# A change to a kernel

A Trainium2 kernel in raw Bass. Each change is traced through the code before it is run; then its result is given, and at the end why.

## The inputs

From the reference program:

~~~python
D_MODEL = 2048
BATCH = 1
SEQ = 256
DEPTH = 2
DEC_BATCH = 1
DEC_SEQ = 32
PAST_LEN = 256
CHUNK = 64
N_MIXERS = 2
N_LRU_LAYERS = (DEPTH + 1) // 2
N_POOL_LAYERS = DEPTH // 2
D_RNN = D_MODEL
LRU_HEADS = 8
LRU_BLOCK = D_RNN // LRU_HEADS
CONV_WIDTH = 4
LRU_C = 8.0
POOL_WINDOWS = (2, 4, 8, 16)
POOL_GROUPS = 4
POOL_GROUP_DIM = D_MODEL // POOL_GROUPS
POOL_STATE = max(POOL_WINDOWS) - 1
MOE_GROUPS = 4
MOE_EXPERTS_PER_GROUP = 4
N_EXPERTS = MOE_GROUPS * MOE_EXPERTS_PER_GROUP
MOE_TOP_K = 2
D_EXPERT = 512
DEEPNORM_ALPHA = (2.0 * DEPTH) ** 0.25
DEEPNORM_BETA = (8.0 * DEPTH) ** -0.25
LN_EPS = 1e-5
kernel_name = "hawk_pool_hmoe_stream_step"
F32 = jnp.float32
~~~

The reference program's inputs, by name, type and shape:

~~~text
x_prompt: float32 [1, 256, 2048]
x_sample: float32 [1, 32, 2048]
state_lru_h: float32 [1, 1, 2048]
state_lru_conv: float32 [1, 1, 3, 2048]
state_pool: float32 [1, 1, 15, 2048]
lru_w_in: float32 [1, 2048, 4096]
lru_conv_w: float32 [1, 4, 2048]
lru_conv_b: float32 [1, 2048]
lru_w_a: float32 [1, 8, 256, 256]
lru_b_a: float32 [1, 8, 256]
lru_w_x: float32 [1, 8, 256, 256]
lru_b_x: float32 [1, 8, 256]
lru_lambda: float32 [1, 2048]
lru_w_out: float32 [1, 2048, 2048]
pool_w: float32 [1, 4, 512, 512]
pool_scale: float32 [1, 2048]
ln_g: float32 [2, 2, 2048]
ln_b: float32 [2, 2, 2048]
moe_router_g_w: float32 [2, 2048, 4]
moe_router_g_b: float32 [2, 4]
moe_router_e_w: float32 [2, 2048, 16]
moe_router_e_b: float32 [2, 16]
moe_w_gate_up: float32 [2, 16, 2048, 1024]
moe_w_down: float32 [2, 16, 512, 2048]
~~~

## The kernel

This version passes the check below. Parts that the changes do not touch are left out, as marked.

~~~python
import numpy as np
import concourse.bass as bass
from concourse import mybir
from contextlib import ExitStack
F32 = mybir.dt.float32
F32R = mybir.dt.float32r
I32 = mybir.dt.int32
ALU = mybir.AluOpType
ACT = mybir.ActivationFunctionType
AX = mybir.AxisListType
D = 2048
KD = D // 128
TP, TS = 256, 32
T = TP + TS
# ... lines 15 to 20 left out
NG, NE = 4, 4
FE = 512
KF = FE // 128
W = 96
ES = 64
MORE = (T - 1) // ES
FLAT = NG - 1
WINS = NG + MORE
OUTSIDE = float(1 << 20)
# ... lines 30 to 39 left out
C_POOL = C_MOE0 + NG * PER_WIN
C_MOE1 = C_POOL + NG
# ... lines 42 to 46 left out
PARTS_LRU = HEADS * PARTS_HEAD
XLO_SPLIT = 10
WINDOW_ORDER = [("gu", 0), ("gu", 1), ("dn", 0), ("gu", 2), ("dn", 1), ("gu", 3), ("dn", 2), ("dn", 3)]
CHUNKS_OF = {"gu": 4, "dn": 2}
WINDOW_POS = {we: sum(CHUNKS_OF[k] for k, _ in WINDOW_ORDER[:i]) for i, we in enumerate(WINDOW_ORDER)}
WINDOW_PARTS = [(kind, e, q) for kind, e in WINDOW_ORDER for q in range(CHUNKS_OF[kind] * PARTS_CHUNK)]
GU_END = [(WINDOW_POS["gu", e] + CHUNKS_OF["gu"]) * PARTS_CHUNK for e in range(NE)]
PAIRS = KD // 2
SLOT_GT_AT = PARTS_CHUNK * 4
# ... lines 56 to 63 stand in the diff
IN_BANK = (4, 5, 6, 7, 0, 1, 4, 5)
TAIL_BANK = 6
BACK_BANK = (0, 1, 5, 6, 7, 2, 3, 4)
QB = 32
LAST_OF_BANK = (2, 0, 1)
LAST_CHUNK = {4: (0, (2, 3)), 5: (1, (2, 3)), 6: (2, (2,)), 7: (2, (3,))}
BANK_LEFT = (3, 2, 0)
OUT_STEP = (16, 32)
V_CW, V_CB, V_BA, V_BX, V_LAM, V_LNG, V_LNB, V_SCALE, V_H0, V_CONV0 = 0, 4, 5, 6, 7, 8, 12, 16, 17, 18
TGP = TG + 1
def parts_base(l):
    return PARTS_LRU + PARTS_OUT + l * NG * PARTS_WIN
# ... lines 76 to 81 left out
LRU_LINKS = 28
MOE_LINKS = 7
class SelfOrder:
    def __init__(self, eng, sem):
        self.eng, self.sem, self.n, self.i, self.per = eng, sem, 0, None, 0
    def start(self, i, per):
        self.i, self.per, self.n = i, per, 0
    def __call__(self, ins):
# ... lines 90 to 95 stand in the diff
    ctx = ExitStack()
    with ctx:
        def sb(name, shape, dt=F32):
            return ctx.enter_context(nc.sbuf_tensor(name, shape, dt))
        def sem(name):
            return ctx.enter_context(nc.semaphore(name))
        with nc.sbuf_tensor("ring_lo", [128, NSLOT, SLOT], F32R) as ring_lo:
            pass
# ... lines 104 to 113 left out
        arena = sb("arena", [128, 12 * TGP])
# ... lines 115 to 124 left out
        before = sb("before", [128, 128])
# ... lines 126 to 129 left out
        tok, rank_vals, gate_vals = vals[:, :, 0:2], vals[:, :, 2:2 + NE], vals[:, :, 2 + NE:NV]
        valid = sb("valid", [128, 3, 1])
# ... lines 132 to 138 left out
        sp = [sb(f"sp{i}", [128, KD]) for i in range(4)]
# ... lines 140 to 151 left out
        logit = sb("logit", [128, 3, 20])
        r4 = [sb(f"r4_{i}", [128, 3, 4]) for i in range(5)]
        E1 = sb("E1", [128, 3, 4])
        gate4 = sb("gate4", [128, 3, 4])
        les = sb("les", [128, 3, 4])
        lprod = sb("lprod", [128, 3, 16])
        r1 = [sb(f"r1_{i}", [128, 3, 1]) for i in range(9)]
        gidx = sb("gidx", [128, 4])
        firstw = sb("firstw", [128, 4])
# ... lines 161 to 164 left out
        slotno = sb("slotno", [128, 3, 1])
# ... lines 166 to 177 left out
        def carve(tensor, at, *shape):
            n = int(np.prod(shape))
            v = tensor[:, at:at + n]
            names = " ".join("abc"[:len(shape)])
            kw = {"abc"[i]: s for i, s in enumerate(shape[1:], 1)}
            return v.rearrange(f"p ({names}) -> p {names}", **kw) if len(shape) > 1 else v
        with nc.sbuf_tensor("work", [128, NPART * PART], F32) as work:
            pass
        whi = sb("whi", [128, NPART, PART], F32R)
        with nc.sbuf_tensor("xsel", [128, KD * NE * ES], F32) as xsel_f:
            pass
        operands = sb("operands", [128, KD * T], F32R)
        yhi = carve(operands, 0, KD, T)
        xsel = carve(xsel_f, 0, KD, NE * ES)
        up = carve(work, 0, FE)
        act = carve(work, FE, 2, KF * W)
        sel = carve(work, 1280, NE, ES)
        spread_to = carve(work, 1536, NE, W)
        slot_iota = carve(work, 1920, WINS * W)
        slot_gate = carve(work, 2688, WINS * NE)
        slot_rank = carve(work, 2720, (WINS + 1) * NE)
        slot_tok = carve(work, 2756, WINS, 2)
        slot_f = carve(work, 2772, 2, WINS)
        members = carve(work, 2788, 3, NG + NG * NE)
# ... lines 202 to 207 stand in the diff
        prow = carve(sqm, 0, 3, 128)
        xTf = xT[:, :, :].rearrange("p k t -> p (k t)")
        ln_row = [xTf[0:W, i * D:(i + 1) * D] for i in range(2)]
        res_row = [ln_row, [arena[0:W, FE:FE + D], xtok[0:W, 2, :]]]
        wg_row = arena[0:2 * KD, 0:512].rearrange("k (p g) -> k p g", g=4)
        we_row = arena[0:2 * KD, 512:2560].rearrange("k (p g) -> k p g", g=16)
        pstrow = arena[0:120, 2560:2816].rearrange("r (a p) -> r a p", a=2)
        prow_out = arena[0:PT, 0:D]
        UC, GG, GS, TR, TX, AA = [carve(arena, i * 2 * TGP, 2, TGP)[:, :, 0:TG] for i in range(6)]
        UC_all = carve(arena, 0, 2, TGP)
        UC_lo, UC_hi = [carve(uc_split, i * 2 * TGP, 2, TGP) for i in (3, 5)]
        gates_hi = gate_hi[:, KD * T:KD * T + 1024]
        TL = carve(sqm, 0, 2, TG)
        sq_last = [sqm[:, 0:T], sqm[:, T:2 * T], uext[:, 0, 0:T], uext[:, 1, 0:T]]
        sq_of = {0: [arena[:, i * T:(i + 1) * T] for i in range(KD - 4)] + sq_last, 2: sq_last * (KD // 4)}
        xtf = xtok[:, :, :].rearrange("p i d -> p (i d)")
        yT = carve(xtf, 0, KD, T)
        PX = PW + TP + PW + TS
        pext, pa, pb = [carve(xsel_f, i * 4 * PX, 4, PX) for i in range(3)]
        pdiff = [carve(work, 0, 4, T), carve(arena, D, 4, T)]
# ... lines 228 to 236 left out
        derived = sem("derived")
        lam_exp = sem("lam_exp")
        vself = sem("vself")
# ... lines 240 to 266 left out
        ex_in = sem("ex_in")
        ex_out = sem("ex_out")
        oh_ready = sem("oh_ready")
# ... lines 270 to 324 left out
        def _(eng):
# ... lines 326 to 382 left out
            def window_loads(l, group, seq, base, first=False):
# ... lines 384 to 386 left out
                for kind, e in WINDOW_ORDER:
                    for c in range(CHUNKS_OF[kind]):
# ... lines 389 to 393 left out
                        elif first and l == 1 and p >= NSLOT - NG:
                            eng.wait_ge(chunks_done, HEADS + (p - 1))
                        else:
                            last = p - NSLOT + (NG if first and l == 1 else 0)
# ... lines 398 to 403 left out
            for l, base in enumerate((C_MOE0, C_MOE1)):
                if l == 1:
                    for g in range(NG):
# ... lines 407 to 412 left out
                for w in range(1, NG):
                    window_loads(l, w, w if l == 0 else w + extra, base)
                eng.wait_ge(route_ready[l], 1)
                n_win = eng.value_load(route_i[0:1, l, 0:1], min_val=NG, max_val=NG + MORE)
                with eng.If(n_win > NG):
                    with eng.Fori(NG, n_win) as w:
                        g = eng.value_load(route_i[0:1, l, bass.ds(w - (NG - 1), 1)], min_val=0, max_val=NG - 1)
# ... lines 420 to 422 left out
                if l == 0:
                    extra = eng.snap(n_win - NG)
# ... lines 425 to 432 left out
        def _(eng):
# ... lines 434 to 440 left out
            eng.affine_select(out=before[:, :], in_=before[:, :], compare_op=ALU.is_gt, fill=0.0, base=0,
                              pattern=[[1, 128]], channel_multiplier=-1).then_inc(consts, 1)
            eng.iota(iota_i[:, :], pattern=[[1, 128]], base=0, channel_multiplier=0).then_inc(consts, 1)
            eng.iota(tok_i[:, :], pattern=[[128, 3]], base=0, channel_multiplier=1).then_inc(consts, 1)
            def moe(l):
# ... lines 446 to 476 left out
                n_win = eng.value_load(route_i[0:1, l, 0:1], min_val=NG, max_val=NG + MORE)
# ... lines 478 to 491 left out
        def _(eng):
            for l in two:
                eng.dma_start(arena[l * KD:(l + 1) * KD, 0:512],
                              A["moe_router_g_w"][l].rearrange("(k p) g -> k (p g)", p=128)).then_inc(wr_in, 16)
                eng.dma_start(arena[l * KD:(l + 1) * KD, 512:2560],
# ... lines 497 to 513 left out
            def evacuate_rows(which, part):
                for n in part:
# ... lines 516 to 518 left out
                    eng.activation(xtok[0:m, i, q * 512:(q + 1) * 512], ps[0:m, ROW_BANK[n % 6], :], ACT.Identity,
                                   scale=trstd[0:m, i:i + 1], bias=tnmr[0:m, i:i + 1]).then_inc(tr_act[which], 1)
# ... lines 521 to 562 left out
            def gelu_tanh(h):
                eng.wait_ge(gin_ready, h + 1)
                eng.activation(GG[:, :, 0:T], GS[:, :, 0:T], ACT.Tanh, scale=0.7978845608028654)\
                   .then_inc(gtanh_ready, 1)
            for h in range(HEADS):
                if h == 1:
# ... lines 569 to 572 left out
                    for t0, m in TILES:
                        eng.dma_start(n_rows[t0:t0 + m, :].rearrange("t (a c) -> t a c", c=256),
                                      place[0:m, 0:256].unsqueeze(1).to_broadcast([m, D // 256, 256])).then_inc(back_in, 16)
# ... lines 576 to 581 left out
                    eng.activation(uext[:, b, TP + 2 * (CW - 1):UX], ps[:, b, TP:T], ACT.Copy)\
                       .then_inc(u_copied, 1)
                for p in range(8, 12):
                    high_part(h * PARTS_HEAD + p)
                    if p == 8:
                        n = 3 * h + 2
                        eng.wait_ge(ring_ready[slot_of(n)], ready_at(n))
                        eng.wait_ge(chunks_done, h)
                        eng.activation(gates_hi, ring_at(n)[:, 0:1024], ACT.Copy).then_inc(gates_hi_ready, 1)
# ... lines 591 to 599 stand in the diff
                if h < HEADS - 1:
                    gelu_tanh(h)
                eng.wait_ge(chunks_done, h + 1)
                for b in range(2):
                    blk = h * 2 + b
                    eng.activation(TR[:, b, :], ps[:, 4 + b, 0:TG], ACT.Tanh, scale=0.5,
                                   bias=half_ba[:, bass.ds(blk, 1)])
                    last = eng.activation(TX[:, b, :], ps[:, 6 + b, 0:TG], ACT.Tanh, scale=0.5,
# ... lines 608 to 610 left out
                for b in range(2):
                    blk = h * 2 + b
                    c = c_lam[:, bass.ds(blk, 1)]
                    eng.activation(AA[:, b, :], TR[:, b, :], ACT.Exp, scale=c, bias=c)
                    last = eng.activation(TL[:, b, :], TR[:, b, :], ACT.Tanh, scale=c, bias=c)
# ... lines 616 to 619 left out
                eng.activation(TL[:, :, :], TL[:, :, :], ACT.Sqrt, scale=-1.0, bias=tiny[:, 0:1])\
# ... lines 621 to 640 left out
            def moe(l):
# ... lines 642 to 652 left out
                eng.wait_ge(ex_in, 2 * l + 1)
                eng.activation(r4[1][:, :, :], r4[0][:, :, :], ACT.Exp).then_inc(ex_out, 1)
                eng.wait_ge(ex_in, 2 * l + 2)
                eng.activation(r1[3][:, :, :], r1[2][:, :, :], ACT.Exp).then_inc(ex_out, 1)
# ... lines 657 to 666 left out
                for dst, name in zip(res_row[l][l:], ("ln_g", "ln_b")[l:]):
                    eng.dma_start(dst, A[name][l, 0:1, :].to_broadcast([W, D])).then_inc(ln_row_in, 16)
                if l == 1:
                    for i, name in enumerate(("ln_g", "ln_b")):
                        eng.dma_start(ln_row[i], A[name][1, 1:2, :].to_broadcast([W, D])).then_inc(ln_row_in, 16)
                base = C_MOE0 if l == 0 else C_MOE1
                def even_rows(w, q):
                    eng.wait_ge(rows_turned[l], w * PAIRS + (q + 1))
                    for b in range(2):
                        k = 2 * q + b
                        last = eng.activation(xsel[:, k, :], ps[:, 6, b * 256:(b + 1) * 256], ACT.Identity,
                                              scale=affine_of[:, l, 0, k:k + 1], bias=affine_of[:, l, 1, k:k + 1])
# ... lines 679 to 687 left out
                def normalise(done, done_sem):
                    if l == 0:
                        eng.wait_ge(znorm_ready[l], done)
                        eng.activation(ZS, ZS, ACT.Identity, scale=zr[0:W, :], bias=zn[0:W, :]).then_inc(done_sem, 1)
                def window(w, first=False, own=False, ahead=False):
# ... lines 693 to 705 left out
                    eng.activation(spread_to[0:ES, :, :], ps[0:ES, 7, 0:NE * W].rearrange("p (e s) -> p e s", e=NE),
                                   ACT.Copy).then_inc(act_ready[l], 1)
                    for e in range(NE):
                        eng.wait_ge(parts_used, seq * PARTS_WIN + (parts0 + GU_END[e]))
                        eng.activation(th[0:ES, :], ps[0:ES, e % 2, :], ACT.Tanh, scale=0.5)
                        eng.activation(up[0:ES, :], ps[ES:2 * ES, e % 2, :], ACT.Copy).then_inc(th_ready[l], 1)
                        eng.wait_ge(act_turned[l], w * (NE + 1) + (e + 2))
                        eng.activation(act[:, e % 2, :], ps[:, 6 + e % 2, 0:KF * W], ACT.Copy).then_inc(act_ready[l], 1)
                        if e == 0 and first and l == 1:
                            eng.wait_ge(slots_full, 3 * l + 3)
                            eng.dma_start(res_row[1][0], A["ln_g"][1, 0:1, :].to_broadcast([W, D])).then_inc(ln_row_in, 16)
                    if ahead:
# ... lines 718 to 721 left out
                for w in range(FLAT):
                    window(w, first=w == 0, ahead=w < FLAT - 1)
                eng.wait_ge(route_ready[l], 1)
                n_win = eng.value_load(route_i[0:1, l, 0:1], min_val=NG, max_val=NG + MORE)
# ... lines 726 to 730 left out
                if l == 0:
                    act_extra.append(eng.snap(n_win - NG))
                    eng.wait_ge(znorm_ready[0], n_win)
                    for q in range(2):
                        c = slice(q * 512, (q + 1) * 512)
                        eng.activation(ZS[:, c], ZS[:, c], ACT.Identity, scale=zr[0:W, :], bias=zn[0:W, :])\
                           .then_inc(rows_last[0], 1)
                    for k in range(0, KD, 2):
                        eng.wait_ge(back_turned, k + 1)
                        g, b = (V_LNG + 1) * KD + k, (V_LNB + 1) * KD + k
                        eng.activation(xT[:, k, :], ps[:, BACK_BANK[k % 8], 0:T], ACT.Identity, scale=prmT[:, g:g + 1],
# ... lines 742 to 759 left out
        def _(eng):
# ... lines 761 to 895 left out
            for i in range(N_OUT):
# ... lines 897 to 899 left out
                if i == 1:
                    eng.wait_ge(router_ready, 1)
                    for l in two:
                        for a in range(2):
                            last = mm(ps[:, 5, 32 + (2 * l + a) * 20:32 + (2 * l + a + 1) * 20],
                                      scol[:, l, a:a + 1].to_broadcast([20, 128]), ident[0:20, 0:20], start=True, stop=True)
# ... lines 906 to 927 left out
            def moe(l):
# ... lines 929 to 933 left out
                eng.wait_ge(oh_ready, 2 * l + 1)
                m = NG + NG * NE
                for i in range(3):
                    for j in range(i + 1):
                        last = mm(ps[:, 4, i * m:(i + 1) * m], (before if j == i else ones)[:, :], members[:, j, :],
# ... lines 939 to 945 left out
                def slots(at, wins, m, c0):
                    for w in wins:
                        for i in range(3):
                            last = mm(ps[0:W, 5, at + w * m:at + (w + 1) * m], P[:, i, w * W:(w + 1) * W],
# ... lines 950 to 969 left out
                def window(w, first=False, own=False, ahead=False):
                    seq = w if l == 0 else w + pe_extra[0]
                    def turn_spread():
                        for e in range(NE):
                            last = nc.tensor.transpose(ps[0:ES, 7, e * W:(e + 1) * W], sel[0:W, e, :], ident[0:W, 0:W])
                        last.then_inc(act_turned[l], 1)
                    def turn_act(e):
                        eng.wait_ge(gated[l], w * NE + (e + 1))
                        eng.wait_ge(act_ready[l], w * (NE + 1) + 1)
                        for f in range(KF):
                            last = mm(ps[:, 6 + e % 2, f * W:(f + 1) * W], th[0:ES, :].rearrange("s (c p j) -> s c j p", c=2, j=2)[:, f // 2, f % 2, :],
                                      spread_to[0:ES, e, :], start=True, stop=True)
                        last.then_inc(act_turned[l], 1)
                    for i, (kind, e, q) in enumerate(WINDOW_PARTS):
                        n = base + i // PARTS_CHUNK
                        if first and i == FIRST_GATES_AT:
                            eng.wait_ge(gate_ready, l + 1)
                            slots(16, range(1), NE, 2 + NE)
                        if first and i == OVER_AT:
                            eng.wait_ge(oh_ready, 2 * l + 2)
                            for a in range(3):
                                for j in range(a + 1):
                                    mm(ps[:, 4, a * NG:(a + 1) * NG], (before if j == a else ones)[:, :],
                                       r4[4][:, j, :], start=(j == 0), stop=(j == a))
                            for j in range(3):
                                last = mm(ps[:, 4, 3 * NG:4 * NG], ones[:, :], r4[4][:, j, :],
# ... lines 996 to 1009 left out
                        if ahead and i in NEXT_AT:
# ... lines 1011 to 1019 left out
                        if kind == "gu":
# ... lines 1021 to 1023 left out
                            for half in range(2):
                                last = mm(ps[half * ES:(half + 1) * ES, e % 2, :], xsel[:, k, e * ES:(e + 1) * ES],
                                          wt[:, half * 512:(half + 1) * 512], start=(k == 0), stop=(k == KD - 1),
                                          tile_position=(0, half * ES))
# ... lines 1028 to 1048 left out
                for w in range(FLAT):
                    window(w, first=w == 0, ahead=w < FLAT - 1)
                eng.wait_ge(route_ready[l], 1)
                n_win = eng.value_load(route_i[0:1, l, 0:1], min_val=NG, max_val=NG + MORE)
                with eng.Fori(FLAT, n_win) as w:
                    window(w, own=True)
                if l == 0:
                    pe_extra.append(eng.snap(n_win - NG))
# ... lines 1057 to 1086 left out
            for g in range(NG):
# ... lines 1088 to 1106 left out
            sum_blocks(2, NG - 1)
# ... lines 1108 to 1110 left out
        def _(eng):
            V = nc.vector
            link = SelfOrder(eng, vself)
            TS_, TT_, STT = V.tensor_scalar, V.tensor_tensor, V.scalar_tensor_tensor
            marks = []
            def signal(s, n=1):
                marks.append(0)
                c = len(marks)
                V.memset(mark[0:1, c:c + 1], 0.0).then_inc(s, n)
# ... lines 1120 to 1125 left out
            V.memset(valid[:, 0:2, :], 1.0)
            link(V.memset(valid[:, 2, :], 0.0))
            link(V.memset(valid[0:32, 2, :], 1.0))
# ... lines 1129 to 1138 left out
            TS_(firstw[:, :], iota_f[:, 0:4], -1.0, 4.0, ALU.mult, ALU.add)
            link(TS_(rcount[:, :], iota_f[:, 0:16], 1.0, None, ALU.add))
            link(V.reciprocal(rcount[:, :], rcount[:, :]))
            signal(uext_free, 1)
            signal(gelu_done, 1)
            signal(head_done, 1)
            for l in two:
                signal(z_done[l], 4)
                signal(vrow[l], 5)
                signal(kept[l], 1)
                signal(rows_ready[l], 2)
                signal(dst_ready[l], 2)
            signal(vaff[1], 2)
            signal(parts_used, NPART)
            signal(u_copied, 2)
            signal(ri_read, 1)
# ... lines 1155 to 1159 left out
            def low_part(p):
# ... lines 1161 to 1163 left out
                TT_(lo_at(n, at), ring_at(n)[:, at * PART:(at + 1) * PART],
                    whi[:, p % NPART, :].bitcast(F32), ALU.subtract).then_inc(lo_ready, 1)
            def low_of_x(k0, k1, t0, t1):
                for a, b in ((k0, min(k1, XLO_SPLIT)), (max(k0, XLO_SPLIT), k1)):
                    if a < b:
# ... lines 1169 to 1171 left out
                        ins = TT_(o, xT[:, a:b, t0:t1], yhi[:, a:b, t0:t1].bitcast(F32), ALU.subtract)
                return ins
            for q in range(4):
                eng.wait_ge(xs_hi, q + 1)
                ins = low_of_x(4 * q, 4 * q + 4, 0, TP)
                ins.then_inc(xs_lo, 1)
                low_part(q)
                if q == 0:
                    eng.wait_ge(xs_tail_hi, 1)
                    ins = low_of_x(0, KD, TP, T)
                    ins.then_inc(xs_tail_lo, 1)
            def decay_rates():
                eng.wait_ge(init_cp, 4)
                lam = prmT[:, V_LAM * KD:(V_LAM + 1) * KD]
                STT(sp[0][:, :], lam, -1.0, lam, ALU.mult, ALU.max).then_inc(derived, 1)
                TS_(half_ba[:, :], prmT[:, V_BA * KD:(V_BA + 1) * KD], 0.5, None, ALU.mult)
                TS_(half_bx[:, :], prmT[:, V_BX * KD:(V_BX + 1) * KD], 0.5, None, ALU.mult)
                eng.wait_ge(lam_exp, 1)
                link(TS_(sp[2][:, :], sp[1][:, :], 2.0, None, ALU.add))
                link(V.reciprocal(sp[2][:, :], sp[2][:, :]))
                link(TT_(sp[1][:, :], sp[1][:, :], sp[2][:, :], ALU.mult))
                link(TT_(sp[2][:, :], sp[1][:, :], sp[1][:, :], ALU.mult))
                link(TS_(sp[3][:, :], sp[2][:, :], 1.0 / 15, None, ALU.mult))
                for q in (13, 11, 9, 7, 5, 3):
                    link(STT(sp[3][:, :], sp[3][:, :], 1.0 / q, sp[2][:, :], ALU.add, ALU.mult))
                link(STT(sp[3][:, :], sp[3][:, :], 1.0, sp[1][:, :], ALU.add, ALU.mult))
                link(TS_(sp[2][:, :], lam, -1.0, 0.0, ALU.mult, ALU.max))
                link(STT(sp[3][:, :], sp[3][:, :], 2.0, sp[2][:, :], ALU.mult, ALU.add))
                TS_(c_lam[:, :], sp[3][:, :], -4.0, None, ALU.mult).then_inc(derived, 1)
                eng.wait_ge(derived, 2)
# ... lines 1202 to 1205 left out
            def low_of_y(q):
# ... lines 1207 to 1210 left out
                TT_(ylo[:, 4 * q:4 * q + 4, :], yT[:, 4 * q:4 * q + 4, :], yhi[:, 4 * q:4 * q + 4, :].bitcast(F32),
                    ALU.subtract).then_inc(ylo_ready, 1)
            def gelu_product(h):
                eng.wait_ge(gtanh_ready, h + 1)
                STT(GG[:, :, 0:T], GG[:, :, 0:T], 1.0, ps[:, 2:4, 0:T], ALU.add, ALU.mult).then_inc(gelu_done, 1)
            for h in range(HEADS):
# ... lines 1217 to 1227 left out
                for b in range(2):
                    lk(TS_(UC[:, b, :], uext[:, b, 0:TG], prm(V_CW, b), prm(V_CB, b), ALU.mult, ALU.add))
                    for k in range(1, CW):
                        i = STT(UC[:, b, :], uext[:, b, k:k + TG], prm(V_CW + k, b), UC[:, b, :], ALU.mult, ALU.add)
# ... lines 1232 to 1237 left out
                V.tensor_copy(cst[:, bass.ds(h * 2, 2), 3:6], uext[:, :, UX - 3:UX]).then_inc(uext_free, 1)
                for p in range(8, 12):
                    low_part(h * PARTS_HEAD + p)
                    if p == 8:
                        eng.wait_ge(gates_hi_ready, h + 1)
                        TT_(lo_at(3 * h + 2, 0), ring_at(3 * h + 2)[:, 0:1024], gates_hi.bitcast(F32), ALU.subtract)\
                            .then_inc(gates_split, 1)
                    if p == 9:
# ... lines 1246 to 1253 stand in the diff
                lk(TS_(GS[:, :, 0:T], GS[:, :, 0:T], 0.044715, 1.0, ALU.mult, ALU.add))
                TT_(GS[:, :, 0:T], GS[:, :, 0:T], ps[:, 2:4, 0:T], ALU.mult).then_inc(gin_ready, 1)
                if h < HEADS - 1:
                    gelu_product(h)
                else:
                    low_of_y(1)
                    low_of_y(2)
                eng.wait_ge(decay_ready, h + 1)
                square = GS if h < HEADS - 1 else uext[:, :, 0:TG]
                lk(TT_(square[:, :, :], AA[:, :, :], AA[:, :, :], ALU.mult))
                STT(TL[:, :, :], square[:, :, :], 1.0, TL[:, :, :], ALU.add, ALU.mult).then_inc(q_ready, 1)
                lk(STT(TX[:, :, :], TX[:, :, :], 1.0, UC[:, :, :], ALU.add, ALU.mult))
# ... lines 1266 to 1268 left out
                lk(STT(TX[:, :, :], TX[:, :, :], 0.5, TL[:, :, :], ALU.mult, ALU.mult))
# ... lines 1270 to 1279 left out
                STT(yT[:, bass.ds(h * 2, 2), 0:TP], GG[:, :, 0:TP], 0.5, TR[:, :, 0:TP], ALU.mult, ALU.mult)
                STT(yT[:, bass.ds(h * 2, 2), TP:T], GG[:, :, TP:T], 0.5, TR[:, :, TG - TS:TG], ALU.mult, ALU.mult)\
                    .then_inc(head_done, 1)
                lk.check()
            def out_add(i):
                eng.wait_ge(parts_used, NPART + PARTS_LRU + (i + 1) * PARTS_CHUNK)
                for b in range(2):
                    k = 2 * i + b
                    STT(z[:, k, :], xT[:, k, :], ALPHA, ps[:, k % 4, 0:T], ALU.mult, ALU.add).then_inc(z_ready[0], 1)
# ... lines 1289 to 1295 left out
            for part in range(NPART, PARTS_OUT):
# ... lines 1297 to 1299 left out
                if part == NPART + 1:
                    keep_state(HEADS - 1)
                    for l in two:
                        gain = prmT[:, (V_LNG + 2 * l) * KD:(V_LNG + 2 * l + 1) * KD]
                        ins = TT_(wrT[:, l, :, :], wrT[:, l, :, :], gain.unsqueeze(1).to_broadcast([128, 20, KD]), ALU.mult)
                    eng.wait_ge(router_sums, 2)
                    V.tensor_copy(srow[:, :, :, :], ps[:, 5, 32:112].rearrange("p (l a j) -> p l a j", l=2, a=2)).then_inc(router_ready, 1)
                    signal(cst_done, 1)
# ... lines 1308 to 1311 left out
            def layer_norm(n):
# ... lines 1313 to 1315 left out
                link(V.memset(logit[:, :, :], 0.0))
# ... lines 1317 to 1323 left out
                link(STT(tvar, tmsq, EPS, tvar, ALU.add, ALU.subtract))
                TS_(tvar, tvar, EPS * 0.5, None, ALU.max).then_inc(var_ready[n], 1)
                eng.wait_ge(std_ready[n], 1)
                link(V.reciprocal(trstd, trstd))
                STT(tnmr, tnmr, -1.0, trstd, ALU.mult, ALU.mult).then_inc(cols_ready, 1)
                eng.wait_ge(cols_ready, l + 1)
                for i in range(3):
                    ins = STT(shift_of[:, i, :], srow[:, l, 0, :], tnmr[:, i:i + 1], srow[:, l, 1, :], ALU.mult, ALU.add)
                link(ins)
                eng.wait_ge(lg_done, l + 1)
                for i, (t0, m) in enumerate(TILES):
                    ins = STT(logit[0:m, i, :], ps[0:m, 6, i * 32:i * 32 + 20], trstd[0:m, i:i + 1], shift_of[0:m, i, :],
                              ALU.mult, ALU.add)
# ... lines 1337 to 1396 stand in the diff
                    link(V.tensor_copy(n_g[:, :], ps[:, 4, 3 * NG:4 * NG]))
                    link(TT_(gw[:, :, :], over_g[:, :, :], ps[:, 4, 0:3 * NG].rearrange("p (i g) -> p i g", i=3), ALU.mult))
                    link(V.tensor_reduce(slot[:, :, 0], gw[:, :, :], AX.X, ALU.add))
                    link(TS_(more[:, :], n_g[:, :], 0.0, None, ALU.is_gt))
                    link(TS_(block[:, :, :], slot[:, :, :], float(ES), None, ALU.is_ge))
                    for m in range(1, MORE):
                        link(STT(more[:, :], n_g[:, :], float(m * ES), more[:, :], ALU.is_gt, ALU.add))
                        if m > 1:
                            link(STT(block[:, :, :], slot[:, :, :], float(m * ES), block[:, :, :], ALU.is_ge, ALU.add))
                    link(STT(slot[:, :, :], block[:, :, :], -float(ES), slot[:, :, :], ALU.mult, ALU.add))
                    link(V.memset(mbase[:, :], 0.0))
                    for g in range(1, NG):
                        link(TT_(mbase[:, g:g + 1], mbase[:, g - 1:g], more[:, g - 1:g], ALU.add))
                    link(TT_(gw[:, :, :], over_g[:, :, :], mbase[:, :].unsqueeze(1).to_broadcast([128, 3, 4]), ALU.mult))
                    link(V.tensor_reduce(first[:, :, 0], gw[:, :, :], AX.X, ALU.add))
                    link(STT(first[:, :, :], first[:, :, :], float(NG), block[:, :, :], ALU.add, ALU.add))
                    link(TS_(slot[:, :, :], slot[:, :, :], 1.0, None, ALU.add))
                    link(STT(first[:, :, :], first[:, :, :], float(W), slot[:, :, :], ALU.mult, ALU.add))
                    link(TT_(first[:, :, :], first[:, :, :], over[:, :, :], ALU.mult))
                    link(TT_(slotno[:, :, :], slotno[:, :, :], first[:, :, :], ALU.add))
                    link(TT_(slot[:, :, :], slot[:, :, :], over[:, :, :], ALU.mult))
                    link(TT_(rank_vals, rank_vals, bc(fit[:, :, :], 4), ALU.mult))
                    link(TT_(rank_vals, rank_vals, bc(slot[:, :, :], 4), ALU.add))
                link(V.memset(slot_rank[:, WINS * NE:], 0.0))
# ... lines 1421 to 1427 stand in the diff
                    link(V.tensor_reduce(r1[5][:, :, 0], r4[1][:, :, :], AX.X, ALU.add))
                    eng.wait_ge(ex_out, 2 * l + 2)
                    link(STT(r1[6][:, :, :], r1[3][:, :, :], 1.0, r1[5][:, :, :], ALU.add, ALU.mult))
                    link(V.reciprocal(r1[6][:, :, :], r1[6][:, :, :]))
                    link(TT_(r1[7][:, :, :], r1[6][:, :, :], r1[3][:, :, :], ALU.mult))
                    link(TT_(gate4[:, :, :], gate4[:, :, :], bc(r1[7][:, :, :], 4), ALU.mult))
                    link(TT_(E1[:, :, :], E1[:, :, :], bc(r1[6][:, :, :], 4), ALU.mult))
                    TT_(gate_vals[:, :, :], gate4[:, :, :], E1[:, :, :], ALU.add).then_inc(gate_ready, 1)
                def more_windows():
                    link(V.memset(route_f[:, :], 0.0))
                    link(V.tensor_reduce(route_f[:, 0:1], more[:, :], AX.X, ALU.add))
                    link(TS_(route_f[:, 0:1], route_f[:, 0:1], float(NG), None, ALU.add))
                    link(TT_(more[:, :], more[:, :], mbase[:, :], ALU.add))
                def route(x):
                    link(TS_(t4[:, :], mbase[:, :], float(x), None, ALU.is_le))
                    link(TT_(t4[:, :], t4[:, :], gidx[:, :], ALU.mult))
                    link(STT(t4[:, :], more[:, :], float(x), t4[:, :], ALU.is_gt, ALU.mult))
                    link(V.tensor_reduce(route_f[:, 1 + x:2 + x], t4[:, :], AX.X, ALU.add))
# ... lines 1446 to 1449 left out
                def places():
# ... lines 1451 to 1453 left out
                    link(TS_(f[0], held, -OUTSIDE, OUTSIDE, ALU.mult, ALU.add))
# ... lines 1455 to 1458 left out
                    else:
                        link(STT(f[0], tk, float(TP), held, ALU.is_ge, ALU.subtract))
                        link(TS_(f[1], tk, float(TP), -OUTSIDE, ALU.is_ge, ALU.mult))
                        link(STT(f[0], f[0], OUTSIDE, tk, ALU.mult, ALU.add))
                        link(TT_(f[1], f[1], tk, ALU.add))
                        link(TS_(f[0], f[0], OUTSIDE, None, ALU.add))
                        link(TS_(f[1], f[1], OUTSIDE - TP, None, ALU.add))
# ... lines 1466 to 1468 left out
                def put_to(done):
                    for i in range(1 + l):
                        ins = V.tensor_copy(dst_now[0:W, i:i + 1], slot_dst[0:W, i, bass.ds(done - 1, 1)])
                    ins.then_inc(dst_ready[l], 1)
                def odd_rows(w, q):
                    eng.wait_ge(rows_turned[l], w * PAIRS + (q + 1))
                    for b in range(2):
                        k = 2 * q + b
                        ins = TS_(xsel[:, k, :], ps[:, 7, b * 256:(b + 1) * 256], affine_of[:, l, 0, k:k + 1],
                                  affine_of[:, l, 1, k:k + 1], ALU.mult, ALU.add)
                    ins.then_inc(xsel_odd[l], 1)
                def choose(lk, ranks):
                    lk(TS_(rslot[0:W, :], ranks, -1.0, None, ALU.add))
                    TT_(sel[0:W, :, :], iota_f[0:W, 0:ES].unsqueeze(1).to_broadcast([W, NE, ES]),
                        rslot[0:W, :].unsqueeze(2).to_broadcast([W, NE, ES]), ALU.is_equal).then_inc(sel_ready[l], 1)
# ... lines 1484 to 1491 left out
                def row_var(done):
# ... lines 1493 to 1496 left out
                    TS_(zr[0:W, :], zmv[0:W, 1:2], EPS, None, ALU.add).then_inc(zvar_ready[l], 1)
                def row_scale(done):
# ... lines 1499 to 1501 left out
                    if l == 0:
                        STT(zn[0:W, :], zmv[0:W, 0:1], -1.0, zr[0:W, :], ALU.mult, ALU.mult).then_inc(znorm_ready[l], 1)
                def row_affine(h):
                    c = slice(h * 1024, (h + 1) * 1024)
                    STT(ZS[:, c], ZS[:, c], zmv[0:W, 0:1], ln_row[0][:, c], ALU.subtract, ALU.mult).then_inc(vaff[l], 1)
                def row_finish(done, h, done_sem):
                    c = slice(h * 1024, (h + 1) * 1024)
                    eng.wait_ge(vaff[l], done * 2 + (h + 1))
                    ins = STT(ZS[:, c], ZS[:, c], zr[0:W, :], ln_row[1][:, c], ALU.mult, ALU.add)
                    if h == 1:
                        ins.then_inc(done_sem, 1)
                def window(w, first=False, own=False, ahead=False):
# ... lines 1514 to 1516 left out
                    if first:
                        eng.wait_ge(slots_full, 3 * l + 2)
                        lk(TS_(gslot[0:W, :], ps[0:W, 5, 16:16 + NE], 0.5, None, ALU.mult))
# ... lines 1520 to 1526 left out
                    TT_(sel[0:W, :, :], sel[0:W, :, :], gslot[0:W, :].unsqueeze(2).to_broadcast([W, NE, ES]), ALU.mult)\
                        .then_inc(sel_ready[l], 1)
                    if first:
                        overflow()
                        if l == 0:
                            for a in range(WINS):
                                ins = TS_(slot_iota[:, a * W:(a + 1) * W], iota_f[:, 0:W], float(a * W), None, ALU.add)
                            link(ins)
# ... lines 1535 to 1552 left out
                    for e in range(NE):
                        eng.wait_ge(th_ready[l], w * NE + (e + 1))
                        lk(STT(th[0:ES, :], th[0:ES, :], 1.0, ps[0:ES, e % 2, :], ALU.add, ALU.mult))
                        TT_(th[0:ES, :], th[0:ES, :], up[0:ES, :], ALU.mult).then_inc(gated[l], 1)
                        if e == 0:
                            if first:
                                eng.wait_ge(slots_full, 3 * l + 3)
                                link(TS_(slot_gate[0:W, :].rearrange("p (w e) -> p w e", e=NE), placed[:, :, 2 + NE:NV], 0.5,
# ... lines 1561 to 1563 left out
                                signal(vgate[l], 1)
                                places()
                                fetch_from(w + 1)
                                signal(vgate[l], 1)
# ... lines 1568 to 1570 left out
                        if e == 1:
                            eng.wait_ge(ln_row_in, 32 + 64 * l)
                            if not first:
                                eng.wait_ge(rows_out[l], w * OUT_STEP[l])
                            lk(STT(ZS, XS, ALPHA, res_row[l][0], ALU.mult, ALU.mult))
                            STT(ZS, res_row[l][1], ALPHA, ZS, ALU.mult, ALU.add).then_inc(kept[l], 1)
                        if e == 0:
                            eng.wait_ge(act_turned[l], w * (NE + 1) + 1)
                            choose(lk, slot_rank[0:W, bass.ds((w + 1) * NE, NE)])
                    if ahead:
                        for q in range(1, PAIRS, 2):
# ... lines 1582 to 1589 stand in the diff
                choose(link, ps[0:W, 5, 2:2 + NE])
                gates()
                for q in range(1, PAIRS, 2):
                    odd_rows(0, q)
                for w in range(FLAT):
                    window(w, first=w == 0, ahead=w < FLAT - 1)
                eng.wait_ge(route_ready[l], 1)
                n_win = eng.value_load(route_i[0:1, l, 0:1], min_val=NG, max_val=NG + MORE)
                with eng.Fori(FLAT, n_win) as w:
# ... lines 1599 to 1601 left out
                if l == 0:
# ... lines 1603 to 1605 left out
                    for t0, m in TILES:
                        TS_(place[0:W, t0:t0 + m], iota_f[0:W, 0:m], float(t0), slot_f[0:W, 0, bass.ds(n_win - 1, 1)],
                            ALU.add, ALU.is_equal)
# ... lines 1609 to 1622 left out
                else:
                    eng.wait_ge(znorm_ready[0], n_win)
                    for q in range(2, 4):
                        c = slice(q * 512, (q + 1) * 512)
                        TS_(ZS[:, c], ZS[:, c], zr[0:W, :], zn[0:W, :], ALU.mult, ALU.add).then_inc(z_done[0], 1)
                    dve_extra.append(eng.snap(n_win - NG))
            def pool_add(g):
                eng.wait_ge(pst_full, g + 1)
                link(TS_(z[:, 4 * g:4 * g + 4, :], xT[:, 4 * g:4 * g + 4, :], ALPHA, None, ALU.mult))
                eng.wait_ge(chunks_done, HEADS + g + 1)
                for b in range(4):
                    k = 4 * g + b
                    c = V_SCALE * KD + k
                    STT(z[:, k, :], ps[:, b, 0:T], prmT[:, c:c + 1], z[:, k, :], ALU.mult, ALU.add)\
# ... lines 1637 to 1641 left out
            def pool_prepare(g):
# ... lines 1643 to 1658 left out
                STT(pd[:, :, 0:TP], src[:, :, PW:Ls], 1.0 / win, xT[:, blk, 0:TP], ALU.mult, ALU.subtract)
                link(STT(pd[:, :, TP:T], src[:, :, Ls + PW:PX], 1.0 / win, xT[:, blk, TP:T], ALU.mult, ALU.subtract))
                rc = rcount[:, 0:win - 1].unsqueeze(1).to_broadcast([128, 4, win - 1])
                link(TT_(src[:, :, PW:PW + win - 1], src[:, :, PW:PW + win - 1], rc, ALU.mult))
                TT_(pd[:, :, 0:win - 1], src[:, :, PW:PW + win - 1], xT[:, blk, 0:win - 1], ALU.subtract)\
                    .then_inc(pool_diff, 1)
                eng.wait_ge(pool_diff, g + 1)
            for k in range(1, KD, 2):
                eng.wait_ge(back_turned, k + 1)
                g, b = (V_LNG + 1) * KD + k, (V_LNB + 1) * KD + k
                TS_(xT[:, k, :], ps[:, BACK_BANK[k % 8], 0:T], prmT[:, g:g + 1], prmT[:, b:b + 1], ALU.mult, ALU.add).then_inc(x_odd, 1)
# ... lines 1670 to 1675 left out
            for g in range(1, NG):
                pool_prepare(g)
                pool_add(g - 1)
            pool_add(NG - 1)
# ... lines 1680 to 1697 left out
~~~

## The check

Each version is built for the chip and then run in the instruction-level simulator with its race detector on. The run must end, and the outputs must be finite and agree with the reference within bounds. A version can fail by a data race, a semaphore race, a deadlock, NaN or inf, wrong values, a read of memory that it has not written, or a refusal by the build. The simulator fills memory that was never written with NaN and refuses most reads of bytes that still belong to an earlier tile.

## Change 1, to the kernel above

~~~diff
--- before.py
+++ after.py
@@ -56,8 +56,8 @@
 TURN_ACT_AT = {GU_END[0] + 6: 0, **{GU_END[e] + 4: e for e in range(1, NE)}}
 NEXT_AT = {GU_END[NE - 1] + 6 + q: q for q in range(PAIRS)}
 OWN_AT = {0: (0, 1), **{2 * q - 2: (q,) for q in range(2, PAIRS)}}
-FIRST_GATES_AT = 1
-OVER_AT = 3
+FIRST_GATES_AT = 5
+OVER_AT = 7
 PLACES_AT = 24
 NV = 2 + 2 * NE
 ROW_BANK = (0, 1, 2, 3, 7, 5)
@@ -90,6 +90,9 @@
         self.n += 1
         ins.then_inc(self.sem, 1)
         self.eng.wait_ge(self.sem, self.n if self.i is None else self.i * self.per + self.n)
+    def also(self, ins):
+        self.n += 1
+        ins.then_inc(self.sem, 1)
     def check(self):
         assert self.n == self.per, (self.n, self.per)
 def encoder_step(nc, A, O):
@@ -202,6 +205,9 @@
         rslot = carve(work, 2848, NE)
         last_block = carve(work, 3584, 512)
         Gh = members[:, :, 0:NG]
+        best, second, masked = [carve(arena, 2816 + i * 60, 15, 4) for i in range(3)]
+        top, runner, first_at = [carve(arena, 2996 + i * 15, 15) for i in range(3)]
+        pair = carve(arena, 3044, 3, 16)
         th = carve(arena, 0, FE)
         P = carve(arena, FE, 3, WINS * W)
         XS, ZS = xtok[0:W, 0, :], xtok[0:W, 1, :]
@@ -591,9 +597,9 @@
                     if p == 9:
                         eng.wait_ge(uc_ready, h + 1)
                         eng.activation(UC_hi[:, :, :], UC_all[:, :, :], ACT.Copy).then_inc(uc_hi_ready, 1)
-                        if h == 0:
-                            eng.wait_ge(derived, 1)
-                            eng.activation(sp[1][:, :], sp[0][:, :], ACT.Exp, scale=-1.0).then_inc(lam_exp, 1)
+                if h == 0:
+                    eng.wait_ge(derived, 1)
+                    eng.activation(sp[1][:, :], sp[0][:, :], ACT.Exp, scale=-1.0).then_inc(lam_exp, 1)
                 eng.wait_ge(parts_used, NPART + (h + 1) * PARTS_HEAD)
                 eng.wait_ge(head_done, h + 1)
                 eng.activation(GS[:, :, 0:T], ps[:, 2:4, 0:T], ACT.Square).then_inc(gsq_ready, 1)
@@ -1246,8 +1252,8 @@
                         eng.wait_ge(uc_hi_ready, h + 1)
                         TT_(UC_lo[:, :, :], UC_all[:, :, :], UC_hi[:, :, :].bitcast(F32), ALU.subtract)\
                             .then_inc(uc_split_ready, 1)
-                        if h == 0:
-                            decay_rates()
+                if h == 0:
+                    decay_rates()
                 if h == HEADS - 1:
                     low_of_y(0)
                 eng.wait_ge(gsq_ready, h + 1)
@@ -1337,60 +1343,57 @@
                 link(ins)
             def bc(v, n):
                 return v.to_broadcast([128, 3, n])
-            def first_max(out, v, m, tmp, tmp1):
-                link(V.tensor_reduce(m[:, :, 0], v[:, :, :], AX.X, ALU.max))
-                link(TT_(tmp[:, :, :], v[:, :, :], bc(m[:, :, :], 4), ALU.is_equal))
-                fw = firstw[:, :].unsqueeze(1).to_broadcast([128, 3, 4])
-                link(TT_(tmp[:, :, :], tmp[:, :, :], fw, ALU.mult))
-                link(V.tensor_reduce(tmp1[:, :, 0], tmp[:, :, :], AX.X, ALU.max))
-                link(TT_(out[:, :, :], tmp[:, :, :], bc(tmp1[:, :, :], 4), ALU.is_equal))
+            def first_max(out, v, m):
+                link(V.tensor_reduce(m, v, AX.X, ALU.max))
+                link(TT_(out, v, m.unsqueeze(2).to_broadcast([128, 15, 4]), ALU.is_equal))
+                link(TT_(out, out, firstw[:, :].unsqueeze(1).to_broadcast([128, 15, 4]), ALU.mult))
+                link(V.tensor_reduce(first_at, out, AX.X, ALU.max))
+                link(TT_(out, out, first_at.unsqueeze(2).to_broadcast([128, 15, 4]), ALU.is_equal))
             def moe(l):
                 lg = logit[:, :, 0:4]
-                link(V.tensor_reduce(r1[0][:, :, 0], lg, AX.X, ALU.max))
-                TT_(r4[0][:, :, :], lg, bc(r1[0][:, :, :], 4), ALU.subtract).then_inc(ex_in, 1)
-                link(TT_(r4[2][:, :, :], lg, bc(r1[0][:, :, :], 4), ALU.is_equal))
-                fw = firstw[:, :].unsqueeze(1).to_broadcast([128, 3, 4])
-                link(TT_(r4[2][:, :, :], r4[2][:, :, :], fw, ALU.mult))
-                link(V.tensor_reduce(r1[1][:, :, 0], r4[2][:, :, :], AX.X, ALU.max))
-                link(TT_(Gh, r4[2][:, :, :], bc(r1[1][:, :, :], 4), ALU.is_equal))
-                link(TT_(Gh, Gh, bc(valid[:, :, :], 4), ALU.mult))
-                for i in range(3):
-                    o = lprod[:, i, :].rearrange("p (g j) -> p g j", g=4)
-                    ins = TT_(o, logit[:, i, 4:20].rearrange("p (g j) -> p g j", g=4),
-                              Gh[:, i, :].unsqueeze(2).to_broadcast([128, 4, 4]), ALU.mult)
-                link(ins)
-                link(V.tensor_reduce(les[:, :, :], lprod[:, :, :].rearrange("p i (g j) -> p i j g", g=4), AX.X, ALU.add))
-                first_max(E1, les, r1[0], r4[2], r1[1])
-                link(STT(les[:, :, :], E1[:, :, :], -1e30, les[:, :, :], ALU.mult, ALU.add))
-                first_max(gate4, les, r1[4], r4[2], r1[1])
-                TT_(r1[2][:, :, :], r1[4][:, :, :], r1[0][:, :, :], ALU.subtract).then_inc(ex_in, 1)
-                link(TT_(les[:, :, :], E1[:, :, :], gate4[:, :, :], ALU.add))
+                groups = logit[:, :, :].rearrange("p i (g j) -> p (i g) j", j=4)
+                of_tile = "p (i g) j -> p i g j"
+                tops = top.rearrange("p (i g) -> p i g", i=3)
+                first_max(best, groups, top)
+                TT_(r4[0][:, :, :], lg, tops[:, :, 0:1].to_broadcast([128, 3, 4]), ALU.subtract).then_inc(ex_in, 1)
+                link.also(TT_(Gh, best.rearrange(of_tile, i=3)[:, :, 0, :], bc(valid[:, :, :], 4), ALU.mult))
+                link(STT(masked, best, -1e30, groups, ALU.mult, ALU.add))
+                first_max(second, masked, runner)
+                link(TT_(masked, best, second, ALU.add))
                 for i in range(3):
                     ins = TT_(members[:, i, NG:].rearrange("p (g j) -> p g j", g=4),
-                              Gh[:, i, :].unsqueeze(2).to_broadcast([128, 4, 4]),
-                              les[:, i, :].unsqueeze(1).to_broadcast([128, 4, 4]), ALU.mult)
+                              Gh[:, i, :].unsqueeze(2).to_broadcast([128, 4, 4]), masked[:, 5 * i + 1:5 * i + 5, :], ALU.mult)
                 ins.then_inc(oh_ready, 1)
-                gw, rank, over_g = r4[2], r4[3], r4[4]
+                gw, over_g = r4[2], r4[4]
+                pos, most, over, fit, both_fit, at_slot = r1[0], r1[1], r1[4], r1[8], r1[7], r1[6]
+                link.also(TT_(runner, runner, top, ALU.subtract))
                 link(TT_(gw[:, :, :], Gh, gidx[:, :].unsqueeze(1).to_broadcast([128, 3, 4]), ALU.mult))
-                link(V.tensor_reduce(slotno[:, :, 0], gw[:, :, :], AX.X, ALU.add))
+                link.also(V.tensor_reduce(slotno[:, :, 0], gw[:, :, :], AX.X, ALU.add))
+                link(TT_(r4[3][:, :, :], runner.rearrange("p (i g) -> p i g", i=3)[:, :, 1:5], Gh, ALU.mult))
+                link.also(TS_(slotno[:, :, :], slotno[:, :, :], float(W), None, ALU.mult))
+                V.tensor_reduce(r1[2][:, :, 0], r4[3][:, :, :], AX.X, ALU.add).then_inc(ex_in, 1)
                 eng.wait_ge(cnt_done, 2 * l + 1)
                 ahead = ps[:, 4, 0:3 * (NG + NG * NE)].rearrange("p (i m) -> p i m", i=3)
-                pos, most, over, fit = r1[0], r1[1], r1[4], r1[8]
                 for i in range(3):
-                    TT_(lprod[:, i, :].rearrange("p (g j) -> p g j", g=4), ahead[:, i, NG:].rearrange("p (g j) -> p g j", g=4),
-                        Gh[:, i, :].unsqueeze(2).to_broadcast([128, 4, 4]), ALU.mult)
+                    link.also(STT(lprod[:, i, :], ahead[:, i, NG:], 1.0, members[:, i, NG:], ALU.add, ALU.mult))
                 link(TT_(gw[:, :, :], Gh, ahead[:, :, 0:NG], ALU.mult))
-                link(V.tensor_reduce(pos[:, :, 0], gw[:, :, :], AX.X, ALU.add))
-                link(V.tensor_reduce(rank[:, :, :], lprod[:, :, :].rearrange("p i (g j) -> p i j g", g=4), AX.X, ALU.add))
-                link(STT(rank_vals, rank[:, :, :], 1.0, les[:, :, :], ALU.add, ALU.mult))
+                link.also(V.tensor_reduce(pos[:, :, 0], gw[:, :, :], AX.X, ALU.add))
+                link(V.tensor_reduce(rank_vals, lprod[:, :, :].rearrange("p i (g j) -> p i j g", g=4), AX.X, ALU.add))
+                link.also(TT_(at_slot[:, :, :], slotno[:, :, :], pos[:, :, :], ALU.add))
                 link(V.tensor_reduce(most[:, :, 0], rank_vals, AX.X, ALU.max))
-                link(TS_(most[:, :, :], most[:, :, :], float(ES), None, ALU.is_gt))
-                link(STT(over[:, :, :], pos[:, :, :], float(W), most[:, :, :], ALU.is_ge, ALU.max))
-                link(TT_(over[:, :, :], over[:, :, :], valid[:, :, :], ALU.mult))
-                link(TT_(fit[:, :, :], valid[:, :, :], over[:, :, :], ALU.subtract))
-                link(STT(slotno[:, :, :], slotno[:, :, :], float(W), pos[:, :, :], ALU.mult, ALU.add))
-                link(STT(slotno[:, :, :], slotno[:, :, :], 1.0, fit[:, :, :], ALU.add, ALU.mult))
-                link(TS_(slotno[:, :, :], slotno[:, :, :], -1.0, None, ALU.add))
+                link(STT(both_fit[:, :, :], most[:, :, :], float(ES), valid[:, :, :], ALU.is_le, ALU.mult))
+                link(STT(fit[:, :, :], pos[:, :, :], float(W), both_fit[:, :, :], ALU.is_lt, ALU.mult))
+                def settle():
+                    link.also(STT(slotno[:, :, :], at_slot[:, :, :], 1.0, fit[:, :, :], ALU.add, ALU.mult))
+                    link(TT_(over[:, :, :], valid[:, :, :], fit[:, :, :], ALU.subtract))
+                    link.also(TS_(slotno[:, :, :], slotno[:, :, :], -1.0, None, ALU.add))
+                    TT_(over_g[:, :, :], Gh, bc(over[:, :, :], 4), ALU.mult).then_inc(oh_ready, 1)
+                    for i in range(3):
+                        link.also(TT_(pair[:, i, :].rearrange("p (g j) -> p g j", g=4), best[:, 5 * i + 1:5 * i + 5, :],
+                                      Gh[:, i, :].unsqueeze(2).to_broadcast([128, 4, 4]), ALU.mult))
+                    link(V.tensor_reduce(les[:, :, :], members[:, :, NG:].rearrange("p i (g j) -> p i j g", g=4), AX.X, ALU.add))
+                    link(V.tensor_reduce(E1[:, :, :], pair.rearrange("p i (g j) -> p i j g", g=4), AX.X, ALU.add))
+                    link(TT_(gate4[:, :, :], les[:, :, :], E1[:, :, :], ALU.subtract))
                 def overflow():
                     eng.wait_ge(cnt_done, 2 * l + 2)
                     block, first, slot = r1[1], r1[7], r1[0]
@@ -1421,7 +1424,10 @@
                 def one_hot(w0, w1):
                     for i in range(3):
                         iota = iota_f[:, 0:W] if w1 == 1 else slot_iota[:, w0 * W:w1 * W]
-                        ins = TS_(P[:, i, w0 * W:w1 * W], iota, slotno[:, i, :], None, ALU.is_equal)
+                        if w1 == 1:
+                            ins = TS_(P[:, i, 0:W], iota, at_slot[:, i, :], fit[:, i, :], ALU.is_equal, ALU.mult)
+                        else:
+                            ins = TS_(P[:, i, w0 * W:w1 * W], iota, slotno[:, i, :], None, ALU.is_equal)
                     ins.then_inc(P_ready, 1)
                 def gates():
                     eng.wait_ge(ex_out, 2 * l + 1)
@@ -1582,8 +1588,7 @@
                             odd_rows(w + 1, q)
                     lk.check()
                 one_hot(0, 1)
-                link(TT_(over_g[:, :, :], Gh, bc(over[:, :, :], 4), ALU.mult))
-                signal(oh_ready, 1)
+                settle()
                 eng.wait_ge(slots_full, 3 * l + 1)
                 link(TS_(zn[0:W, :], ps[0:W, 5, 1:2], -OUTSIDE, OUTSIDE, ALU.mult, ALU.add))
                 TT_(src_now[0:W, :], zn[0:W, :], ps[0:W, 5, 0:1], ALU.add).then_inc(src_ready[l], 1)
~~~

### Trace

1. The hunks, in order.
 - `FIRST_GATES_AT` 1→5 and `OVER_AT` 3→7: PE order in the first window, banks 5 and 4, `gate_ready`, `oh_ready`, `slots_full`, `cnt_done`.
 - `SelfOrder.also`: increments `vself` and `n` without a wait.
 - New arena views `best`, `second`, `masked`, `top`, `runner`, `first_at`, `pair`.
 - ScalarE's `lam_exp` Exp moves after the loop over p = 8..11.
 - VectorE's `decay_rates()` moves the same way.
 - Router: 15-row `first_max`, new `members`, `rank_vals`, `fit`, `settle`, reusing `r1[6]`, `r1[7]`, `r4[3]`.
 - `one_hot(0, 1)` uses two pointer scalars.
 - `settle()` replaces the `over_g` link plus `signal(oh_ready, 1)`.

2. PE order. Does a later position close a cycle? At i=5 PE waits `gate_ready >= l+1`. VectorE gives it at the end of `gates()`, which comes before `odd_rows(0, q)` and `window(0)`. At i=7 PE waits `oh_ready >= 2l+2`, given in `settle()`, earlier still. VectorE then waits `slots_full, 3*l+2` inside `window`, and `cnt_done, 2*l+2` in `overflow()`. PE needs nothing from inside VectorE's window to pass parts 0 to 7, unless `turn_spread` stands among them. Its call site is left out. It writes bank 7, which also receives the turned rows, and the first `turn_act` is at GU_END[0]+6 = 22, so a place that early is unlikely but not printed.

3. Banks at those places. `slots(16, ...)` writes bank 5 after `gate_ready`. VectorE's reads of bank 5 columns 0:2 (`zn`, `src_now`) and 2:6 (`choose`) precede `gates()`, with links after them. The overflow counts write bank 4 after `oh_ready` 2l+2. VectorE's last reads of the old counts (`lprod`, then `gw`) precede `link(TT_(gw ...))`. Both are ordered.

4. `also`. Can a wait on `vself` pass with an earlier `also` unfinished? `also` raises `n`, and the next `link` waits for the whole total, which needs every increment. All increments come from VectorE, whose queue the Trainium skill calls strict FIFO. No smaller subset meets the wait. What remains is whether any result of an `also` is read before the next full link; steps 8 to 10 check that.

5. Arena space. TG is left out; TP + 3 + TS = 291 gives TGP 292 and an arena of 3504 columns. WINS = 4+4 = 8, so `P` covers 512 to 512+3·768 = 2816. `best`, `second`, `masked` cover 2816 to 2996; `top`, `runner`, `first_at` end at 3041; `pair` covers 3044 to 3092. This fits and misses `P`, `th`, `res_row[1]` (to 2560) and `pstrow` (to 2816).
 Overlaps in time: `sq_of[0]` squares 9 and 10 cover 2592 to 3168 and are read by PE for the norm sums. `moe(0)` starts after `std_ready` and `lg_done`, whose variance comes from those sums. `pdiff[1]` covers 2048 to 3200 and is read by PE in the pool; `pool_add` waits `chunks_done, HEADS + g + 1` for every group before the next norm. In the other direction, the last read of these views by `moe(0)` is in `settle()`, linked, long before `pool_prepare`. AA and TX were already overwritten by the squares.

6. Decay move. Does ScalarE or VectorE wait in a circle? VectorE finishes `low_part` 8..11, increments `derived`, then waits `lam_exp >= 1`. ScalarE finishes `high_part` 8..11, waits `derived >= 1` and increments `lam_exp`. Neither needs the other's moved block for parts 10 and 11. VectorE's wait on `gsq_ready` follows `decay_rates()`, and ScalarE's Square follows the Exp. No cycle.

7. Who now orders `half_ba` before ScalarE's TR Tanh? It is written after the `derived` 1 increment, and no longer before `low_part(10)`; for h = 0 the path through parts and `chunks_done` does not cover it. For h = 0, `gelu_tanh(0)` runs first and waits `gin_ready >= 1`. That increment is on the `GS` multiply, behind `decay_rates()` in VectorE's queue and behind its links. `half_ba`, `half_bx` and `c_lam` are covered by the same wait.

8. `first_max` on 15 rows. `logit` "p i (g j) -> p (i g) j" has strides 20 and 4, which merge to 15 steps of 4. Row 5i holds group logits, rows 5i+1..5i+4 the experts. Each of its five operations is linked. Is `-1e30` safe? It gives best·(−1e30) + v, finite; unused tile-2 partitions hold 0 by the memset, and ties resolve through `firstw`. `Gh` is an `also`, followed by a link on `masked`, and next read after more links. `masked` is rewritten only after the second `first_max` has been linked. `members` for tile i is Gh × (best+second) of rows 5i+1..5i+4, [128,4,4] on all sides: the old expert sum, placed in the chosen group. PE reads it after `oh_ready`, on the last of three in-order writes.

9. Up to `cnt_done`. `runner -= top` is an `also`; the `gw` link covers it before `r4[3]` reads it. The `slotno` reduce is an `also`, covered by the `r4[3]` link before `slotno *= W`. `r1[2]` reads the linked `r4[3]`: second minus best of the chosen group, the old value. `ex_in` rises twice per layer, as ScalarE waits. For an invalid token it is 0 and exp gives 1, finite.

10. Counts. `lprod` = (ahead+1)·members reads one PSUM and one SBUF operand, and is covered by the `gw` link. `pos` is covered by the `rank_vals` link before `at_slot` reads it; `slotno*W` by the earlier `gw` link. `at_slot` is covered by the `most` link. Summing (ahead+1)·members over groups equals (rank+1)·les, since only one group is nonzero. `fit` = (pos<96)·(most<=64)·valid is the complement of the old `over` within valid, and `over` = valid − fit agrees.

11. `one_hot(0, 1)`: (iota == at_slot)·fit. Both pointer scalars are fp32, as VectorE's one dtype for both requires. With group 0 and pos 10, column 10 is 1. With group 1, at_slot >= 96 matches nothing. An unfit token gives 0. This equals the old comparison against slotno, which was −1 for unfit tokens.

12. `settle()`. `slotno` (`also`) is covered by the `over` link before the −1. `over_g` reads the linked `over` and carries `oh_ready` itself; PE reads `r4[4]` after it, and `overflow()` reads it on VectorE only after `cnt_done` 2l+2, which PE gives after that. `pair` is covered by the `les` link; then `E1`, then `gate4` = les − E1, the second one-hot. `gates()` rewrites `r1[6]` and `r1[7]`, while `at_slot` was last read before several links and `both_fit` before those. `overflow()` reuses `r1[0]`, `r1[1]`, `r1[7]` with no reader of the old names left, and keeps `over` and `fit`.

13. Build. Every new pattern has at most three free dims, and the transposed reduce has the old form. A left-out line using the removed name `rank` cannot be excluded; the printed overflow lines use `rank_vals`.

14. No fault follows from the printed lines. The riskiest access is ScalarE's read of `half_ba` after the moved `decay_rates()`, closed by `eng.wait_ge(gin_ready, h + 1)` in `gelu_tanh`. Next is the arena overlap with `pdiff[1]`, closed by `eng.wait_ge(chunks_done, HEADS + g + 1)`. The forecast is a pass, with the unseen place of `turn_spread` as the remaining doubt.

Verdict before the run: it passes the check (chance of passing: 87 in 100).

### Result

The version passed the check. It also gave the right result on a Trainium2 chip.

## Why change 1 passed

A near version failed with a data race:

~~~text
RaceCondition: Single-core race (core 0)
WRITE(slotno) without proper synchronization with prior op READ(slotno) which is DVE instruction #464, but this WRITE is only synchronized with DVE instructions through #463.
Prior Instruction I-10323 : DVE TensorScalarPtr wait:S[vself]>=59 out=[dt.float32@arena_set+512:[[3504, 128], [1, 96]]] in=[dt.float32@iota_f_set:[[128, 128], [1, 96]], dt.float32@slotno_set:[[3, 128], [1, 1]], dt.float32@r1_8_set:[[3, 128], [1, 1]]] op0=AluOpType.is_equal reverse0=False op1=AluOpType.mult reverse1=False apply_transpose=False is_tensor_scalar_addr=False is_scalar_tensor_tensor=False is_tensor_tensor_scan=False negate_second_output=False 
[cut]
~~~

From that version to this one:

~~~diff
--- before.py
+++ after.py
@@ -1366,5 +1366,5 @@
                 ins.then_inc(oh_ready, 1)
                 gw, over_g = r4[2], r4[4]
-                pos, most, over, fit, both_fit = r1[0], r1[1], r1[4], r1[8], r1[7]
+                pos, most, over, fit, both_fit, at_slot = r1[0], r1[1], r1[4], r1[8], r1[7], r1[6]
                 link.also(TT_(runner, runner, top, ALU.subtract))
                 link(TT_(gw[:, :, :], Gh, gidx[:, :].unsqueeze(1).to_broadcast([128, 3, 4]), ALU.mult))
@@ -1380,10 +1380,10 @@
                 link.also(V.tensor_reduce(pos[:, :, 0], gw[:, :, :], AX.X, ALU.add))
                 link(V.tensor_reduce(rank_vals, lprod[:, :, :].rearrange("p i (g j) -> p i j g", g=4), AX.X, ALU.add))
-                link.also(TT_(slotno[:, :, :], slotno[:, :, :], pos[:, :, :], ALU.add))
+                link.also(TT_(at_slot[:, :, :], slotno[:, :, :], pos[:, :, :], ALU.add))
                 link(V.tensor_reduce(most[:, :, 0], rank_vals, AX.X, ALU.max))
                 link(STT(both_fit[:, :, :], most[:, :, :], float(ES), valid[:, :, :], ALU.is_le, ALU.mult))
                 link(STT(fit[:, :, :], pos[:, :, :], float(W), both_fit[:, :, :], ALU.is_lt, ALU.mult))
                 def settle():
-                    link.also(STT(slotno[:, :, :], slotno[:, :, :], 1.0, fit[:, :, :], ALU.add, ALU.mult))
+                    link.also(STT(slotno[:, :, :], at_slot[:, :, :], 1.0, fit[:, :, :], ALU.add, ALU.mult))
                     link(TT_(over[:, :, :], valid[:, :, :], fit[:, :, :], ALU.subtract))
                     link.also(TS_(slotno[:, :, :], slotno[:, :, :], -1.0, None, ALU.add))
@@ -1426,5 +1426,5 @@
                         iota = iota_f[:, 0:W] if w1 == 1 else slot_iota[:, w0 * W:w1 * W]
                         if w1 == 1:
-                            ins = TS_(P[:, i, 0:W], iota, slotno[:, i, :], fit[:, i, :], ALU.is_equal, ALU.mult)
+                            ins = TS_(P[:, i, 0:W], iota, at_slot[:, i, :], fit[:, i, :], ALU.is_equal, ALU.mult)
                         else:
                             ins = TS_(P[:, i, w0 * W:w1 * W], iota, slotno[:, i, :], None, ALU.is_equal)
~~~

The easiest place to break is the first write in `settle()`, which follows `one_hot(0, 1)` directly. The comparisons in `one_hot` are not passed to `link`; only the last carries `then_inc(P_ready, 1)`, and VectorE does not wait for it. `link.also(STT(slotno...` adds no wait before itself either, so whatever it overwrites must not be an operand of those comparisons.

In the near version they read `slotno` as a pointer scalar. The message names the pair: the read is DVE instruction #464, writing arena from column 512 (`P[:, 0, 0:W]`), and the write of `slotno` is synchronized only through #463. That is a write after read, with both on VectorE. The rule that decides it, that queue order alone does not order the pair, comes from the message. The Trainium skill reports a same-engine read after write as unsafe, but gives no measurement for this direction.

The passing version writes the sum to `at_slot` (`r1[6]`) and compares with `at_slot[:, i, :]`. `settle()` then only reads `at_slot` and writes `slotno`, so the unlinked comparisons share no written bytes with that write. The earlier read of `slotno` that forms `at_slot` is followed by the `most` link. `fit` is only read there, and `r1[6]` is next written in `gates()`, after the links in `settle()`. The chip run was also right.

The trace in hindsight. The forecast was right, but its reasons cover the deciding place only in part. Step 11 saw that the comparison uses `at_slot`, and step 12 placed the reuse of `r1[6]` after several links. Neither asked what the first write of `settle()` overwrites behind the unlinked comparisons.
Step 4 is false: "What remains is whether any result of an `also` is read before the next full link". An `also` can also overwrite an operand of an earlier unlinked read, as the near run shows. Step 14 ranked `half_ba` and the arena overlap as riskiest and left this pair out.
Steps 2 and 13 rested on left-out lines, the place of `turn_spread` and a use of `rank`; the pass settles both for this version.

To carry over. When waits between VectorE instructions are thinned out, check each unwaited write against the operands, pointer scalars included, of the earlier instructions that no wait yet covers, as well as checking reads of unwaited results.
